# A change to a kernel

A Trainium2 kernel in raw Bass. Each change is traced through the code before it is run; then its result is given, and at the end why.

## The inputs

From the reference program:

~~~python
D_MODEL = 1024
BATCH = 1
SEQ = 1024
DEPTH = 2
N_MIXERS = 2
N_SB = (DEPTH + 1) // 2
N_MLA = DEPTH // 2
HEAD_DIM = 64
N_SB_HEADS = 12
N_MLA_HEADS = 12
MLA_Q_RANK = 768
MLA_KV_RANK = 256
MLA_NOPE = 64
MLA_ROPE = 32
MLA_QK = MLA_NOPE + MLA_ROPE
MLA_V = 64
N_MEM = 256
N_MEM_HEADS = 4
MEM_HEAD_DIM = 64
MEM_Q = N_MEM_HEADS * MEM_HEAD_DIM
MIX_WIDTH = N_SB_HEADS * HEAD_DIM + MEM_Q
SB_IN = 3 * N_SB_HEADS * HEAD_DIM + MEM_Q
MLA_IN = MLA_Q_RANK + MLA_KV_RANK + MLA_ROPE + MEM_Q
D_FF = -(-8 * D_MODEL // (3 * 256)) * 256
Q_BLOCK = 128
ROPE_THETA = 10000.0
EPS = 1e-6
kernel_name = "hybrid_stickbreak_mla_memory_swiglu"
_drawn_inputs = setup_inputs
def setup_inputs(seed: int = 0) -> dict:
    key = jax.random.key(seed)
    ks = iter(jax.random.split(key, 32))
    def w(shape, fan_in, extra=1.0):
        return jax.random.normal(next(ks), shape, jnp.float32) * (fan_in ** -0.5) * extra
    def gain(shape):
        return 1.0 + 0.05 * jax.random.normal(next(ks), shape, jnp.float32)
    res_scale = (2.0 * DEPTH) ** -0.5
    x = jax.random.normal(next(ks), (BATCH, SEQ, D_MODEL), jnp.float32)
    mem = jax.random.normal(next(ks), (BATCH, N_MEM, D_MODEL), jnp.float32)
    offset = jax.random.randint(next(ks), (BATCH, 1), 0, 1024, dtype=jnp.int32)
    positions = offset + jnp.arange(SEQ, dtype=jnp.int32)[None, :]
    return {
        "x": x,
        "mem": mem,
        "positions": positions,
        "ln_attn": gain((DEPTH, D_MODEL)),
        "w_out": w((DEPTH, MIX_WIDTH, D_MODEL), MIX_WIDTH, res_scale),
        "ln_mem": gain((DEPTH, D_MODEL)),
        "w_mem_kv": w((DEPTH, D_MODEL, 2 * MEM_Q), D_MODEL),
        "g_qn_mem": gain((DEPTH, MEM_HEAD_DIM)),
        "g_kn_mem": gain((DEPTH, MEM_HEAD_DIM)),
        "ln_ffn": gain((DEPTH, D_MODEL)),
        "w_ffn_gu": w((DEPTH, D_MODEL, 2 * D_FF), D_MODEL),
        "w_ffn_down": w((DEPTH, D_FF, D_MODEL), D_FF, res_scale),
        "sb_w_in": w((N_SB, D_MODEL, SB_IN), D_MODEL),
        "mla_w_in": w((N_MLA, D_MODEL, MLA_IN), D_MODEL),
        "mla_q_norm": gain((N_MLA, MLA_Q_RANK)),
        "mla_w_q_up": w((N_MLA, MLA_Q_RANK, N_MLA_HEADS * MLA_QK), MLA_Q_RANK),
        "mla_kv_norm": gain((N_MLA, MLA_KV_RANK)),
        "mla_w_kv_up": w((N_MLA, MLA_KV_RANK, N_MLA_HEADS * (MLA_NOPE + MLA_V)), MLA_KV_RANK),
        "mla_g_qn": gain((N_MLA, MLA_QK)),
        "mla_g_kn": gain((N_MLA, MLA_QK)),
    }
def setup_inputs(seed=0):
    import zlib
    import numpy as np
    out = dict(_drawn_inputs(seed))
    spreads = {}
    factors = {'ln_attn': 3.249,
     'ln_mem': 8.0,
     'g_qn_mem': 8.0,
     'g_kn_mem': 8.0,
     'mla_q_norm': 8.0,
     'mla_kv_norm': 8.0,
     'mla_g_qn': 8.0,
     'mla_g_kn': 8.0}
    for name, (base, spread) in spreads.items():
        noise = np.random.default_rng([zlib.crc32(name.encode()), seed]).standard_normal(out[name].shape)
        drawn = base * np.exp(spread * noise) if base else spread * noise
        out[name] = __import__('jax').numpy.asarray(drawn.astype(out[name].dtype))
    for name, factor in factors.items():
        out[name] = (out[name] * factor).astype(out[name].dtype)
    return out
~~~

## The kernel

This version passes the check below. Parts that the changes do not touch are left out, as marked.

~~~python
from contextlib import ExitStack
import concourse.bass as bass
import numpy as np
from concourse import mybir
P = 128
F32 = mybir.dt.float32
F32R = mybir.dt.float32r
I32 = mybir.dt.int32
ALU = mybir.AluOpType
ACT = mybir.ActivationFunctionType
AX = mybir.AxisListType.X
D = 1024
S = 1024
ND, NS = D // P, S // P
HALF = 512
DEPTH = 2
HD = 64
# ... lines 18 to 20 left out
QK = NOPE + ROPE
Q_RANK, KV_RANK = 768, 256
MEM, MEM_HEADS = 256, 4
MEM_Q = MEM_HEADS * HD
FF = 2816
NF = FF // P
# ... lines 27 to 30 left out
BASE = 16512
HT_AT = BASE
CONST_AT = HT_AT + 2 * ND * S * 4
WORK_AT = CONST_AT + 5 * 1024
X_AT = 229344 - NS * D * 4
class Memory:
    def __init__(self, nc, at, end):
        self.nc, self.at, self.end = nc, at, end
# ... lines 39 to 44 left out
class Phase(ExitStack):
# ... lines 46 to 48 left out
    def semaphore(self, name):
# ... lines 50 to 56 left out
def as_f32(ap):
    return ap.bitcast(F32)
def product3(pe, out, l_hi, l_lo, r_hi, r_lo, first, last):
    pe.matmul(out, l_hi, r_hi, start=first, stop=False, skip_group_check=True)
    pe.matmul(out, l_hi, r_lo, start=False, stop=False, skip_group_check=True)
    return pe.matmul(out, l_lo, r_hi, start=False, stop=last, skip_group_check=True)
def make_constants(nc, k):
    with Phase(nc) as ctx:
        made = ctx.semaphore("const_made")
# ... lines 66 to 92 left out
def project_and_swiglu(nc, tag, k, x, x_dram, x_att, a_dram, ot_dram, w_out, gain, w_gu, w_down, ht, psum, store_to):
    KB = 1024
    def place(name, at, shape, dtype=F32, base=WORK_AT, end=X_AT):
        return Memory(nc, base + int(at * KB), end)(f"{tag}_{name}", shape, dtype)
    NH = ND // 2
    NU = NF
# ... lines 99 to 108 left out
    b11, b21, b22, b12 = (place(n, at, [P, NH, HALF]) for n, at in (("b11", 0), ("b21", 8), ("b22", 28), ("b12", 74)))
    t2 = [place(f"t2_{c}", at, [P, HALF]) for c, at in enumerate((100, 102, 104.5, 82))]
# ... lines 111 to 113 left out
    s1, s2, s3, s4 = (place(f"s{n + 1}", 64 + 2 * n, [P, NH, P]) for n in range(4))
    p1, u2, u3, u4 = (place(n, at, [P, HALF]) for n, at in (("p1", 16), ("u2", 18), ("u3", 80), ("u4", 82)))
    cs = [place(f"c{q}", 72 + 2 * q, [P, HALF]) for q in range(4)]
    gate = [place(f"gate{q}", 2 * q, [P, HALF]) for q in range(4)]
    hid = place("hid", 8, [P, 2, S])
    def operand(name, at, base, end):
        return {h: place(f"{name}_{h}", at + 8 * (h == "lo"), [P, NH, HALF], F32R, base, end) for h in ("hi", "lo")}
    B11, B21, T2, T1 = (operand(n, 16 * i, HT_AT, CONST_AT) for i, n in enumerate(("B11", "B21", "T2", "T1")))
# ... lines 122 to 133 stand in the diff
    mix_bank = lambda n: n if n < 8 else n - 8
    evac_bank = lambda g, m: m % 4 if g == 0 else 2 + m % 5
    TURNS = (0, 4, 1, 5, 2, 6, 3, 7)
    def b_raw(g, c):
        return ((b11, b21), (b12, b22))[g][c // NH][:, c % NH, :]
    def stationary(n, s):
        first, second = slice(0, P), slice(P, 2 * P)
        return (raw[s][:, 0:NH, first], raw[s][:, NH:ND, first], s2[:], s1[:], s3[:], s4[:], raw[s][:, NH:ND, second])[n]
    PRODUCTS = 7
    FROM_S = {2: 2, 3: 1, 4: 3, 5: 4}
    FREED = {1: 1, 2: 2, 3: 3, 4: 5, 5: 6, 6: 7}
    C_READY = (1, 5, 6, 7)
    C_AT = (0, 3, 1, 2)
    QUARTERS = ((0, 0), (0, 1), (1, 0), (1, 1))
    LAST = NU - 1
    def hidden(q):
        fq, h = QUARTERS[q]
        return hid[:, fq, h * HALF:(h + 1) * HALF]
    with Phase(nc) as ctx:
        sem = lambda n: ctx.semaphore(f"{tag}_{n}")
        x_in = [sem(f"x_in{t}") for t in range(NS)]
        w_in, o_in = [sem(f"w_in{s}") for s in range(2)], [sem(f"o_in{s}") for s in range(3)]
        (g_in, w_hi_done, w_lo_done, o_hi_done, o_lo_done, w_used, made, mixed, squared, root, inverse, normed, turned,
         b_raw_done, b_hi, b_lo, t1_made, t2_made, t3_made, t4_made, x_out) = (
            sem(n) for n in ("g_in", "w_hi_done", "w_lo_done", "o_hi_done", "o_lo_done", "w_used", "made", "mixed",
                             "squared", "root", "inverse", "normed", "turned", "b_raw_done", "b_hi", "b_lo", "t1_made",
                             "t2_made", "t3_made", "t4_made", "x_out"))
        gu_in = [sem(f"gu_in{s}") for s in range(2)]
# ... lines 162 to 218 stand in the diff
                sp.dma_start(w_raw[c % 2][:], w_out[c * P:(c + 1) * P, :]).then_inc(w_in[c % 2], 16)
                if c >= 3:
# ... lines 221 to 231 left out
            for t in range(6, NS):
                sp.wait_ge(mixed, 2 * (t + 1))
                sp.dma_start(x_att[t * P:(t + 1) * P, :], x[:, t, :]).then_inc(x_out, 16)
# ... lines 235 to 237 left out
            load_gu(0, 1)
# ... lines 239 to 270 stand in the diff
                u = 2 * i + b
                a11, a12 = stationary(0, b), stationary(1, b)
                a21, a22 = raw[b][:, 0:NH, P:2 * P], stationary(6, b)
                pool.wait_ge(gu_in[b], 16 * (i + 1))
                for n, (out, left, right, op) in enumerate(((s1, a21, a22, ALU.add), (s2, s1[:], a11, ALU.subtract),
                                                            (s3, a11, a21, ALU.subtract), (s4, a12, s2[:], ALU.subtract))):
                    if n == 0 and not first:
                        pool.wait_ge(op_lo_done, PRODUCTS * (u - 1) + 4)
                    if n == 1:
                        pool.wait_ge(s_made, 4 * u + 1)
                    if n == 2 and not first:
                        pool.wait_ge(op_lo_done, PRODUCTS * (u - 1) + 5)
                    if n == 3:
                        pool.wait_ge(s_made, 4 * u + 2)
# ... lines 285 to 304 stand in the diff
            pool.wait_ge(w_used, 7)
            sums(0, 0, True)
            pool.wait_ge(t2_made, NH)
            for c in range(NH):
                pool.wait_ge(t1_made, c + 1)
                pool.tensor_tensor(b12[:, c, :], b22[:, c, :], b12[:, c, :], ALU.subtract).then_inc(t3_made, 1)
                pool.wait_ge(t2_made, c + 1)
# ... lines 312 to 318 stand in the diff
                u = 2 * i + b
# ... lines 320 to 323 left out
                if not first:
                    act.wait_ge(product_made, PRODUCTS * (u - 1) + n + 1)
# ... lines 326 to 337 left out
            def unit(i, b, first, last):
                following = (i, 1) if b == 0 else (i + 1, 0)
                first_product(i, b, first and b == 0)
                for n in range(PRODUCTS):
                    if not (last and b == 1):
                        upper_op(*following, n)
                    if b == 0 and n in (1, 4, 5, 6):
                        silu(i, (1, 4, 5, 6).index(n), first)
# ... lines 346 to 363 stand in the diff
                    act.wait_ge(squared, t)
                act.activation(junk[:], x[:, t, :], ACT.Square, accum_out=ss[:, t:t + 1]).then_inc(squared, 1)
            def deviations(g):
                act.wait_ge(squared, 4 * (g + 1))
                act.activation(std[:, four(g)], ss[:, four(g)], ACT.Sqrt, bias=k["eps"][:, 0:1],
                               scale=1.0 / D).then_inc(root, 1)
# ... lines 370 to 430 left out
            for n in range(PRODUCTS):
                upper_op(0, 1, n)
                if n in silu_after:
                    silu(0, silu_after.index(n), True)
            unit(0, 1, True, False)
# ... lines 436 to 442 stand in the diff
                for t in tiles:
                    dve.wait_ge(x_in[t], 16)
                    for half in range(2):
                        n, cols = 2 * t + half, slice(half * HALF, (half + 1) * HALF)
                        dve.wait_ge(made, n + 1)
                        dve.tensor_tensor(x[:, t, cols], psum[mix_bank(n)][:], x[:, t, cols], ALU.add).then_inc(mixed, 1)
# ... lines 449 to 458 left out
                dve.tensor_tensor(op["lo"][:, c, :], src, as_f32(op["hi"][:, c, :]), ALU.subtract).then_inc(b_lo, 1)
# ... lines 460 to 471 left out
            def unit(i, b, first, last, lowers=True):
                u = 2 * i + b
                following = (i, 1) if b == 0 else (i + 1, 0)
                for n in range(PRODUCTS):
# ... lines 476 to 491 left out
                    elif n == 5:
                        free(i, b, 1, first)
                        combine(cs[1], psum[5], u4, ALU.add)
                    elif n == 6:
                        free(i, b, 2, first)
                        dve.wait_ge(combined, PRODUCTS * u + 4)
# ... lines 498 to 516 stand in the diff
                                  ALU.subtract).then_inc(o_lo_done, 1)
            mix((0, 1, 2, 3))
# ... lines 519 to 544 left out
            for n in range(2, PRODUCTS):
# ... lines 546 to 558 left out
                else:
                    dve.wait_ge(combined, 4)
# ... lines 561 to 564 left out
                lower_op(0, 1, n)
            unit(0, 1, True, False)
# ... lines 567 to 590 stand in the diff
                u = 2 * i + b
                pe.wait_ge(op_lo_done, PRODUCTS * u + n + 1)
                if not first:
                    if n == 0:
                        pe.wait_ge(p1_done, u)
                    else:
                        pe.wait_ge(combined, PRODUCTS * (u - 1) + FREED[n])
                for c in range(NH):
                    if first:
                        pe.wait_ge(b_lo, 4 * n + c + 1)
                    last = product3(pe, psum[n][:], op_hi[n][:, c, :], op_lo[n][:, c, :],
                                    moving[n]["hi"][:, c, :], moving[n]["lo"][:, c, :], c == 0, c == NH - 1)
                last.then_inc(product_made, 1)
            def step(i, first, last):
# ... lines 605 to 629 stand in the diff
                pe.wait_ge(normed, 4 * (g + 1))
                if g == 0:
# ... lines 632 to 645 left out
            for wave, ns in enumerate((range(8), range(8, 12), range(12, 16))):
                for c in range(ND):
                    pe.wait_ge(w_lo_done, c + 1)
                    pe.wait_ge(o_lo_done, c + 1)
                    for n in ns:
# ... lines 651 to 653 left out
                        cols, rows = slice(half * HALF, (half + 1) * HALF), slice(t * P, (t + 1) * P)
# ... lines 655 to 668 left out
            for n in range(2, PRODUCTS):
                product(0, 0, n, True)
            for n in range(PRODUCTS):
                product(0, 1, n)
# ... lines 673 to 679 stand in the diff
                 query_scale=None):
        self.nc, self.k, self.jobs, self.causal, self.ring = nc, k, jobs, causal, ring
        self.keys_of, self.blocks_of, self.scores, self.values, self.store = keys_of, blocks_of, scores, values, store
# ... lines 683 to 694 left out
        (self.scores_made, self.raw_max, self.nmax_done, self.exp_done, self.inv_done, self.rows_done,
         self.turned, self.hi_done, self.split_done, self.pv_made, self.tmp_done, self.out_done) = (
            ctx.semaphore(f"{tag}_{n}") for n in (
                "scores_made", "raw_max", "nmax_done", "exp_done", "inv_done", "rows_done", "turned",
                "hi_done", "split_done", "pv_made", "tmp_done", "out_done"))
        self.stored = [ctx.semaphore(f"{tag}_stored{s}") for s in range(2)]
        self.ns, self.nj = 4 * len(jobs), len(jobs)
        self.first = [sum(blocks_of(half) for _, half in jobs[:n]) for n in range(len(jobs) + 1)]
# ... lines 703 to 706 left out
        steps, made, exps, inverses, rows = [], 0, 0, 0, 0
# ... lines 708 to 754 left out
        step = ("V",) + self.of(tau)
# ... lines 756 to 876 left out
    def sync(self, sp, turn=0):
        for n, (h, half) in enumerate(self.jobs):
            sp.wait_ge(self.out_done, 1 + turn * self.nj + n + 1)
            sp.dma_start(self.store(h, half, turn), self.o_out[n % 2][:]).then_inc(self.stored[n % 2], 16)
    def finish(self, sp, turns=1):
# ... lines 882 to 887 left out
def memory_heads(nc, tag, k, x, x_dram, ln, mem_dram, ln_mem, w_kv, g_q, g_k, w_q, ht, psum, ot_dram, ahead):
    KB = 1024
    def place(name, at, shape, dtype=F32):
        return Memory(nc, WORK_AT + at * KB, X_AT)(f"{tag}_{name}", shape, dtype)
    NM = MEM // P
    NKH, NQH = NM * MEM_HEADS, NS * MEM_HEADS
    QG = NQH // 2
# ... lines 895 to 921 left out
        sem = lambda n: ctx.semaphore(f"{tag}_{n}")
# ... lines 923 to 1062 left out
                    dve.scalar_tensor_tensor(ht["lo"][:, c, group(g)], psum[n % 4][:], gcol[:, c:c + 1],
                                             as_f32(ht["hi"][:, c, group(g)]), ALU.mult, ALU.subtract).then_inc(lo_done, 1)
# ... lines 1065 to 1093 left out
                dve.scalar_tensor_tensor(mt["lo"][:, c, :], psum[c % 4][:, 0:MEM], mcol[:, c:c + 1],
                                         as_f32(mt["hi"][:, c, :]), ALU.mult, ALU.subtract).then_inc(m_lo, 1)
# ... lines 1096 to 1197 left out
        at = Attend(nc, ctx, f"{tag}a", mem, psum, k, jobs, lambda tile: MEM, lambda half: MEM // P, False, scores,
                    lambda h, j: v[:, j, h, :],
                    lambda h, half, turn: ot_dram[SB_Q + h * HD:SB_Q + (h + 1) * HD, half * HALF:(half + 1) * HALF],
                    mem, 4, psum["pair"], plan=[8]+[min(32,8+2*(t+1)) for t in range(16)], extras=ahead.extras)
# ... lines 1202 to 1224 left out
        self.raw, self.hi, self.lo, self.sources, self.extras = raw, hi, lo, sources, extras
# ... lines 1226 to 1259 left out
    rows = w_in_dram.rearrange("(c p) n -> p c n", p=P)
# ... lines 1261 to 1263 left out
    out_bank, bank = psum[6], psum[7]
# ... lines 1265 to 1267 left out
    NC = len(chained)
# ... lines 1269 to 1281 left out
        sem = lambda n: ctx.semaphore(f"{tag}_{n}")
# ... lines 1283 to 1290 left out
        stored = [sem(f"stored{s}") for s in range(2)]
# ... lines 1292 to 1311 left out
            def store(g):
                for n, c in enumerate((1, 0)):
                    sp.wait_ge(out_done, 2 * g + n + 1)
                    row = g * P if c else (g + 1) * P - P
                    sp.dma_start(ot_dram[bass.ds(row, P), c * HALF:(c + 1) * HALF], o_out[n][:]).then_inc(stored[n], 16)
# ... lines 1317 to 1338 left out
            def step(t, g, last):
                if t < NB:
                    f = first_col[t]
                    pool.wait_ge(run_hi_done, NB * g + t + 1)
                    wait(pool, sums_made, g, NB, t - NR + 3)
                    pool.tensor_tensor(run_lo[t % NR][:, f:HALF], run[t % NR][:, f:HALF],
                                       as_f32(run_hi[t % NR][:, f:HALF]), ALU.subtract).then_inc(run_split, 1)
                if not last:
                    for i, c in LOWER.get(t, ()):
                        lower(i, c, g + 2)
# ... lines 1349 to 1382 left out
            def step(t, g, last):
                if t < NB:
                    f, s = first_col[t], soft[t % NA]
                    act.wait_ge(abs_done, NB * g + t + 1)
                    act.activation(s[:, f:HALF], s[:, f:HALF], ACT.Exp, scale=-1.0).then_inc(exp_done, 1)
                if exists(t + 1, g, last):
                    magnitude(t + 1, g)
                if t < NB:
                    act.wait_ge(exp_done, NB * g + t + 1)
                    act.activation(s[:, f:HALF], s[:, f:HALF], ACT.Ln, bias=1.0).then_inc(soft_done, 1)
                b = t - LAG_U
                if exists(b, g, last):
                    f = first_col[b % NB]
                    act.wait_ge(sums_made, NB * g + b + 1)
                    wait(act, pv_made, g, NB, b - NW + 1)
                    act.activation(wt[b % NW][:, f:HALF], psum[b % NZ][:, f:HALF], ACT.Exp).then_inc(weight_done, 1)
                beside(t, g, last)
# ... lines 1400 to 1468 left out
            def step(t, g, last):
                if t < NB:
                    f, r = first_col[t], run[t % NR]
                    dve.wait_ge(soft_done, NB * g + t + 1)
                    wait(dve, run_split, g, NB, t - NR + 1)
                    dve.scalar_tensor_tensor(r[:, f:HALF], psum[t % NZ][:, f:HALF], 0.0,
                                             soft[t % NA][:, f:HALF], ALU.max, ALU.add).then_inc(sp_done, 1)
                b = t - 1
                if exists(b, g, last):
                    f, r = first_col[b % NB], run[b % NR]
                    if b % NB in chained:
                        dve.wait_ge(run_added, NC * g + n_chained[b % NB] - (NC if b < 0 else 0))
                    else:
                        dve.wait_ge(sp_done, NB * g + b + 1)
                    wait(dve, sums_made, g, NB, b - NR + 3)
                    dve.tensor_copy(run_hi[b % NR][:, f:HALF], r[:, f:HALF]).then_inc(run_hi_done, 1)
                if t in chained:
                    fn, r = first_col[t - 2], run[t % NR]
                    dve.wait_ge(sp_done, NB * g + t + 1)
                    dve.tensor_tensor(r[:, fn:HALF], r[:, fn:HALF], run[(t - 2) % NR][:, fn:HALF],
                                      ALU.add).then_inc(run_added, 1)
                b = t - LAG_PV + 0
                if b % NB in END and exists(b, g, last):
                    n = END[b % NB]
                    dve.wait_ge(pv_made, NB * g + b + 1)
                    wait(dve, stored[n], g, 16, -16 if b < 0 else 0)
                    dve.tensor_copy(o_out[n][:], out_bank[:]).then_inc(out_done, 1)
                beside(t, g, last)
# ... lines 1497 to 1603 left out
def latent_inputs(nc, tag, k, w_dram, q_gain, kv_gain, positions, g_q, g_k, ht, cq, ckv, table, k_rot, k_ss, at, psum, wk):
    H = ROPE // 2
    NQ, NK, KVW = Q_RANK // P, KV_RANK // P, KV_RANK + ROPE
    PW = Q_RANK // 2
# ... lines 1608 to 1622 left out
    rows = w_dram.rearrange("(c p) n -> c p n", p=P)
# ... lines 1624 to 1626 left out
        sem = lambda n: ctx.semaphore(f"{tag}_{n}")
# ... lines 1628 to 1685 left out
                    dve.scalar_tensor_tensor(dst["lo"][:, c, cols], psum[6 + n % 2][:], gcol[:, col:col + 1],
                                             as_f32(dst["hi"][:, c, cols]), ALU.mult, ALU.subtract).then_inc(lo_done, 1)
# ... lines 1688 to 1820 left out
def latent_heads(nc, tag, k, w_q_up, w_kv_up, g_k, cq, ckv, table, k_rot, k_ss, at, psum, ot_dram):
# ... lines 1822 to 1824 left out
    G, HT, H = NS * 2, NS // 2, ROPE // 2
# ... lines 1826 to 1860 left out
    with Phase(nc) as ctx:
# ... lines 1862 to 1873 left out
        sem = lambda n: ctx.semaphore(f"{tag}_{n}")
# ... lines 1875 to 1883 left out
        bank = psum[7]
# ... lines 1885 to 1936 left out
                pool.tensor_tensor(wk["lo"][:], wk_raw[:], as_f32(wk["hi"][:]), ALU.subtract).then_inc(wk_lo, 1)
# ... lines 1938 to 1959 left out
                pool.tensor_tensor(qt["lo"][:, h, columns(half)], q32[:, h, columns(half)], as_f32(qt["hi"][:, h, columns(half)]), ALU.subtract).then_inc(q_split, 1)
            def step(what, g):
                kind, n = what.split()[0], what.split()[-1]
                if kind == "ksq":
                    square_keys(int(n), g)
                elif kind == "krot":
                    rotate_keys(int(n), g)
                elif kind == "qlo":
                    lower_scaled(int(n), g)
                elif kind == "wq":
                    lower_queries(int(n), g + 1)
                elif kind == "wk":
                    lower_keys(g + 1)
                elif kind == "v0":
                    lower_values(0, 2 * g)
                elif kind == "v1":
                    lower_values(1, 2 * g - 1)
# ... lines 1977 to 2124 left out
                    dve.scalar_tensor_tensor(kt["lo"][:, h, cols], bank_of(what, g)[:], gcol[:, 0:1],
                                             as_f32(kt["hi"][:, h, cols]), ALU.mult, ALU.subtract).then_inc(k_split, 1)
# ... lines 2127 to 2137 left out
        def _(pe):
# ... lines 2139 to 2161 left out
            def prepare(pe, what, g):
                kind, n = what.split()[0], what.split()[1:]
                if kind == "kv":
# ... lines 2165 to 2168 left out
                    for i in range(2):
                        out, rows = bank_of(what, g)[:, i * 2 * P:(i + 1) * 2 * P], slice((2 * u + i) * P, (2 * u + i + 1) * P)
# ... lines 2171 to 2174 left out
                elif kind == "q":
                    u, part = int(n[0]), int(n[1])
# ... lines 2177 to 2225 left out
def build(nc, a, out):
    with ExitStack() as ctx:
        banks = ctx.enter_context(nc.psum_tensor("banks", [P, 8, HALF], F32))
        psum = {b: banks[:, b, :] for b in range(8)}
        psum["pair"] = [banks[:, 2 * i:2 * i + 2, :].rearrange("p a b -> p (a b)") for i in range(2)]
# ... lines 2231 to 2237 stand in the diff
        k["eps"] = mem("eps", [P, 1])
# ... lines 2239 to 2297 left out
~~~

## The check

Each version is built for the chip and then run in the instruction-level simulator with its race detector on. The run must end, and the outputs must be finite and agree with the reference within bounds. A version can fail by a data race, a semaphore race, a deadlock, NaN or inf, wrong values, a read of memory that it has not written, or a refusal by the build. The simulator fills memory that was never written with NaN and refuses most reads of bytes that still belong to an earlier tile.

## Change 1, to the kernel above

~~~diff
--- before.py
+++ after.py
@@ -122,12 +122,21 @@
     T3 = operand("T3", 84, WORK_AT, X_AT)
     B22, T4 = (operand(n, 16 * i, X_AT, X_AT + 32 * KB) for i, n in enumerate(("B22", "T4")))
     moving = [B11, B21, T2, T1, T3, B22, T4]
-    a_raw = [place(f"a_raw{e}", 18 * e, [P, HALF], F32, HT_AT, CONST_AT) for e in range(2)]
-    dn_raw = [place(f"dn_raw{e}", 18 * e + 2, [P, D], F32, HT_AT, CONST_AT) for e in range(2)]
-    a_hi, a_lo = ([place(f"a_{h}{e}", 18 * e + at, [P, HALF], F32R, HT_AT, CONST_AT) for e in range(2)]
-                  for h, at in (("hi", 6), ("lo", 8)))
-    dn_hi, dn_lo = ([place(f"dn_{h}{e}", 18 * e + at, [P, D], F32R, HT_AT, CONST_AT) for e in range(2)]
-                    for h, at in (("hi", 10), ("lo", 14)))
+    NC = NU // 2
+    LEFT = ("a11", "a12", "a22", "s1", "s2", "s3", "s4")
+    DOWN = (("a11", "b11"), ("a12", "b21"), ("s4", "b22"), ("s1", "t1"), ("s2", "t2"), ("s3", "t3"), ("a22", "t4"))
+    HELD_AT = {"b11": "b11", "b21": "b21", "b22": "b22", "b12": "b12", "t1": "b11", "t2": "b11", "t3": "b22", "t4": "b11"}
+    NDOWN, RING = NC * len(DOWN), 4
+    mixed_hid = {n: place(f"mixed_{n}", at, [P, HALF]) for n, at in (("s1", 100), ("s2", 102), ("s4", 104.5))}
+    a_raw = [place(f"a_raw{r}", 20 + 2 * r, [P, HALF]) for r in range(RING)]
+    A_AT, W_AT = (64, 68, 44, 48), (28, 32, 36, 40)
+    a_hi, a_lo = ([place(f"a_{h}{r}", A_AT[r] + at, [P, HALF], F32R) for r in range(RING)] for h, at in (("hi", 0), ("lo", 2)))
+    wd_hi, wd_lo = ([place(f"wd_{h}{r}", W_AT[r] + at, [P, HALF], F32R) for r in range(RING)] for h, at in (("hi", 0), ("lo", 2)))
+    in_ht = lambda n, i, slot: place(f"{n}_{i}", 2 * slot, [P, HALF], F32, HT_AT, CONST_AT)
+    held = {"b11": [in_ht("d11", i, i) for i in range(NC)], "b21": [in_ht("d21", i, NC + i) for i in range(NC)],
+            "b22": [in_ht("d22", i, 2 * NC + i) for i in range(NC - 1)] + [place("d22_10", 94, [P, HALF])],
+            "b12": [place(f"d12_{i}", 52 + 2 * i if i < 6 else 84 + 2 * (i - 6), [P, HALF]) for i in range(NC)]}
+    d1 = [place(f"d1_{m}", at, [P, HALF]) for m, at in enumerate((96, 98, 16, 18))]
     gu_rows = w_gu.rearrange("(c p) f -> p c f", p=P)
     outs = [(t, n) for t in range(NS) for n in range(D // HALF)]
     four = lambda g: slice(4 * g, 4 * g + 4)
@@ -162,57 +171,95 @@
         s_made, op_hi_done, op_lo_done, product_made, p1_done, combined, silu_done, hid_done = (
             sem(n) for n in ("s_made", "op_hi_done", "op_lo_done", "product_made", "p1_done", "combined", "silu_done",
                              "hid_done"))
-        hid_out = [sem(f"hid_out{fq}") for fq in range(2)]
-        a_in, dn_in, x_back = [sem(f"a_in{e}") for e in range(2)], [sem(f"dn_in{e}") for e in range(2)], sem("x_back")
-        a_hi_done, a_lo_done, dn_hi_done, dn_lo_done, dn_used, dn_made, added, stored = (
-            sem(n) for n in ("a_hi_done", "a_lo_done", "dn_hi_done", "dn_lo_done", "dn_used", "dn_made", "added", "stored"))
+        left_out = {n: sem(f"left_out_{n}") for n in LEFT}
+        a_in, x_back = [sem(f"a_in{r}") for r in range(RING)], sem("x_back")
+        d_in = {n: [sem(f"{n}_in{r}") for r in range(RING)] for n in ("b11", "b21", "b22", "b12")}
+        sheared, a_hi_done, a_lo_done, wd_hi_done, wd_lo_done, dn_used, dn_made, d1_done, added, stored = (
+            sem(n) for n in ("sheared", "a_hi_done", "a_lo_done", "wd_hi_done", "wd_lo_done", "dn_used", "dn_made", "d1_done",
+                             "added", "stored"))
+        summed = {n: sem(f"{n}_summed") for n in ("t1", "t2", "t3", "t4")}
         block = ctx.enter_context(nc.Block())
         def pairs(eng, step):
             step(0, True, False)
             with eng.Fori(1, NU // 2 - 1) as i:
                 step(i, False, False)
             step(NU // 2 - 1, False, True)
-        def down_chunks(eng, step):
-            for h in range(2):
-                for e in range(2):
-                    step(h, 0, e)
-                with eng.Fori(1, NF // 2 - 1) as i:
-                    for e in range(2):
-                        step(h, i, e)
-                for e in range(2):
-                    step(h, NF // 2 - 1, e)
-        def opens(i):
-            return isinstance(i, int) and i == 0
-        def closes(i):
-            return isinstance(i, int) and i == NF // 2 - 1
+        quarter = lambda r, c: (slice(4 * r, 4 * r + 4), slice(c * HALF, (c + 1) * HALF))
+        ADDS = ((("x", 0, 0),), (("x", 0, 0),), (("x", 0, 1),), (("x", 0, 1), ("x", 1, 1)), (("u",), ("ux", 0, 1)),
+                (("u",), ("ux", 1, 0), ("ux", 1, 1)), (("x-", 1, 0),))
+        order_of_adds = [(p, m, n) for p, ops in enumerate(ADDS) for m in range(4) for n in range(len(ops))]
+        nth_add = {key: n + 1 for n, key in enumerate(order_of_adds)}
+        last_read = lambda p, m: nth_add[p, m, max(n for n, op in enumerate(ADDS[p]) if op[0] != "ux")]
+        def before(p, m, n):
+            what = ADDS[p][n]
+            if what[0] == "ux":
+                return nth_add[p, m, 0]
+            same = [nth_add[q, m, i] for q, ops in enumerate(ADDS[:p]) for i, op in enumerate(ops)
+                    if op[1:] == what[1:] and (what[0] == "u") == (op[0] == "u")]
+            return max(same, default=0)
+        def wait_used(eng, g):
+            p, i = divmod(g, NC)
+            if i == NC - 1:
+                eng.wait_ge(dn_made, 4 * (p + 1))
+            else:
+                eng.wait_ge(dn_used, (NC - 1) * p + i + 1)
         @block.sync
         def _(sp):
             def load_gu(i, b):
                 sp.dma_start(raw[b][:], gu_rows[:, :, bass.ds(i * 2 * P + b * FF, 2 * P)]).then_inc(gu_in[b], 16)
+            def keep(name, i):
+                src = mixed_hid[name][:] if name in mixed_hid else hidden({"a11": 0, "a12": 2, "a22": 3, "s3": 1}[name])
+                sp.dma_start(a_dram[bass.ds(i * P + LEFT.index(name) * NC * P, P), :], src).then_inc(left_out[name], 16)
+            def keep_plain(i, n):
+                sp.wait_ge(hid_done, 4 * i + (1, 2, 4)[n])
+                keep(("a11", "a22", "a12")[n], i)
+            def keep_sheared(i, n):
+                sp.wait_ge(sheared, 4 * i + n + 1)
+                keep(("s1", "s3", "s2", "s4")[n], i)
             def step(i, first, last):
                 if not last:
-                    for b in range(2):
-                        sp.wait_ge(op_lo_done, PRODUCTS * (2 * i + b + 1))
-                        load_gu(i + 1, b)
-                for fq, n in enumerate((3, 4)):
-                    sp.wait_ge(hid_done, 4 * i + n)
-                    sp.dma_start(a_dram[bass.ds((2 * i + fq) * P, P), :], hid[:, fq, :]).then_inc(hid_out[fq], 16)
-            def load_down(h, i, e):
-                n = NF * h + 2 * i + e
-                if h or not opens(i):
-                    sp.wait_ge(a_lo_done, n - 1)
-                    sp.wait_ge(dn_lo_done, n - 1)
-                else:
-                    sp.wait_ge(product_made, PRODUCTS * LAST + 2 + e)
-                if closes(i) and h == 0 and e == 0:
-                    for fq in range(2):
-                        sp.wait_ge(hid_out[fq], 16 * (NU // 2))
-                sp.dma_start(a_raw[e][:], a_dram[bass.ds((2 * i + e) * P, P), h * HALF:(h + 1) * HALF]).then_inc(a_in[e], 16)
-                sp.dma_start(dn_raw[e][:], w_down[bass.ds((2 * i + e) * P, P), :]).then_inc(dn_in[e], 16)
-            def store(h):
-                for t in range(4 * h, 4 * h + 4):
-                    sp.wait_ge(added, 2 * (t + 1))
-                    sp.dma_start(store_to[t * P:(t + 1) * P, :], x[:, t, :]).then_inc(stored, 16)
+                    sp.wait_ge(op_lo_done, PRODUCTS * (2 * i + 1))
+                    load_gu(i + 1, 0)
+                if not first:
+                    for n in range(4):
+                        keep_sheared(i - 1, n)
+                if not last:
+                    sp.wait_ge(op_lo_done, PRODUCTS * (2 * i + 2))
+                    load_gu(i + 1, 1)
+                    for n in range(3):
+                        keep_plain(i, n)
+            def load_left(g):
+                p, i = divmod(g, NC)
+                name = DOWN[p][0]
+                if g >= RING:
+                    sp.wait_ge(a_lo_done, g - RING + 1)
+                sp.wait_ge(left_out[name], 16 * (i + 1) + (16 if name in ("s1", "s2", "s3", "s4") else 0))
+                sp.dma_start(a_raw[g % RING][:], a_dram[(LEFT.index(name) * NC + i) * P:(LEFT.index(name) * NC + i + 1) * P, :]
+                             ).then_inc(a_in[g % RING], 16)
+            def load_right(name, i):
+                r, c = int(name[1]) - 1, int(name[2]) - 1
+                sp.dma_start(held[name][i][:], w_down[(2 * i + r) * P:(2 * i + r + 1) * P, c * HALF:(c + 1) * HALF]
+                             ).then_inc(d_in[name][i % RING], 16)
+            def load_down(g):
+                p, i = divmod(g, NC)
+                load_left(g)
+                if p < 3:
+                    if g >= RING:
+                        sp.wait_ge(wd_hi_done, g - RING + 1)
+                    load_right(DOWN[p][1], i)
+                if p in (1, 2) and (g - NC) % 2 == 0:
+                    j = (g - NC) // 2
+                    if j >= RING:
+                        sp.wait_ge(summed["t1"], j - RING + 1)
+                    load_right("b12", j)
+            def store(r, c, p, n):
+                rows, cols = quarter(r, c)
+                for m in range(4):
+                    t = 4 * r + m
+                    sp.wait_ge(added, nth_add[p, m, n])
+                    sp.dma_start(store_to[t * P:(t + 1) * P, cols], x[:, t, cols]).then_inc(stored, 16)
+            for name in ("s1", "s2", "s3", "s4"):
+                sp.sem_inc(left_out[name], 16)
             for c in range(ND):
                 if c >= 2:
                     sp.wait_ge(w_lo_done, c - 1)
@@ -239,32 +286,29 @@
             step(0, True, False)
             with sp.Fori(1, NU // 2 - 1) as i:
                 step(i, False, False)
-            for fq in range(2):
-                sp.wait_ge(hid_out[fq], 16 * (NU // 2 - 1))
-            for e in range(2):
-                load_down(0, 0, e)
-            step(NU // 2 - 1, False, True)
+            step(NC - 1, False, True)
+            sp.wait_ge(op_lo_done, PRODUCTS * (LAST + 1))
+            sp.wait_ge(product_made, PRODUCTS * LAST + 2)
+            for g in range(RING):
+                load_down(g)
             sp.wait_ge(product_made, PRODUCTS * (LAST + 1))
-            for t in range(NS):
-                sp.dma_start(x[:, t, :], x_att[t * P:(t + 1) * P, :]).then_inc(x_back, 16)
-            with sp.Fori(1, NF // 2 - 1) as i:
-                for e in range(2):
-                    load_down(0, i, e)
-            for e in range(2):
-                load_down(0, NF // 2 - 1, e)
-            for e in range(2):
-                load_down(1, 0, e)
-            with sp.Fori(1, 4) as i:
-                for e in range(2):
-                    load_down(1, i, e)
-            store(0)
-            with sp.Fori(4, NF // 2 - 1) as i:
-                for e in range(2):
-                    load_down(1, i, e)
-            for e in range(2):
-                load_down(1, NF // 2 - 1, e)
-            store(1)
-            sp.wait_ge(stored, 16 * NS)
+            for g in range(RING, NDOWN):
+                if g == 6:
+                    keep_plain(NC - 1, 0)
+                if g in (8, 10):
+                    keep_plain(NC - 1, g // 2 - 3)
+                if g in (13, 15, 17, 19):
+                    keep_sheared(NC - 1, (g - 13) // 2)
+                load_down(g)
+                if 5 <= g < 5 + NS:
+                    sp.dma_start(x[:, g - 5, :], x_att[(g - 5) * P:(g - 4) * P, :]).then_inc(x_back, 16)
+                if g == 3 * NC + 2:
+                    store(0, 0, 1, 0)
+                if g == 6 * NC:
+                    store(0, 1, 4, 1)
+            store(1, 1, 5, 2)
+            store(1, 0, 6, 0)
+            sp.wait_ge(stored, 16 * 4 * 4)
         @block.gpsimd
         def _(pool):
             def sums(i, b, first):
@@ -285,20 +329,41 @@
                         if not first:
                             pool.wait_ge(op_lo_done, PRODUCTS * (u - 1) + 6)
                     pool.tensor_tensor(out[:], left, right, op).then_inc(s_made, 1)
+            def shear(i, n, first):
+                a11, a21, a12, a22 = (hidden(q)[:] for q in range(4))
+                name, out, left, right, op = (("s1", mixed_hid["s1"][:], a21, a22, ALU.add),
+                                              ("s3", a21, a11, a21, ALU.subtract),
+                                              ("s2", mixed_hid["s2"][:], mixed_hid["s1"][:], a11, ALU.subtract),
+                                              ("s4", mixed_hid["s4"][:], a12, mixed_hid["s2"][:], ALU.subtract))[n]
+                if n == 0:
+                    pool.wait_ge(hid_done, 4 * i + 4)
+                if n >= 2:
+                    pool.wait_ge(sheared, 4 * i + (1, 3)[n - 2])
+                if name in mixed_hid:
+                    pool.wait_ge(left_out[name], 16 * i + 16)
+                pool.tensor_tensor(out, left, right, op).then_inc(sheared, 1)
+            def hide(i, n, first):
+                q = C_AT[n]
+                pool.wait_ge(combined, PRODUCTS * (2 * i + 1) + C_READY[n])
+                pool.wait_ge(silu_done, 4 * i + n + 1)
+                if not first:
+                    name = ("a11", "s3", "a12", "a22")[q]
+                    pool.wait_ge(left_out[name], 16 * i + (16 if name == "s3" else 0))
+                pool.tensor_tensor(hidden(q), cs[q][:], gate[q][:], ALU.mult).then_inc(hid_done, 1)
             def step(i, first, last):
                 sums(i, 1, False)
+                if not first:
+                    for n in range(4):
+                        shear(i - 1, n, first)
                 if not last:
                     sums(i + 1, 0, False)
-                for n, q in enumerate(C_AT):
-                    pool.wait_ge(combined, PRODUCTS * (2 * i + 1) + C_READY[n])
-                    pool.wait_ge(silu_done, 4 * i + n + 1)
-                    if not first:
-                        pool.wait_ge(hid_out[QUARTERS[q][0]], 16 * i)
-                    pool.tensor_tensor(hidden(q), cs[q][:], gate[q][:], ALU.mult).then_inc(hid_done, 1)
-            def lower_down(h, i, e):
-                n = NF * h + 2 * i + e
-                pool.wait_ge(dn_hi_done, n + 1)
-                pool.tensor_tensor(dn_lo[e][:], dn_raw[e][:], as_f32(dn_hi[e][:]), ALU.subtract).then_inc(dn_lo_done, 1)
+                    for n in range(4):
+                        hide(i, n, first)
+            def lower_right(g):
+                p, i = divmod(g, NC)
+                pool.wait_ge(wd_hi_done, g + 1)
+                pool.tensor_tensor(wd_lo[g % RING][:], held[HELD_AT[DOWN[p][1]]][i][:], as_f32(wd_hi[g % RING][:]),
+                                   ALU.subtract).then_inc(wd_lo_done, 1)
             for c in range(ND):
                 pool.wait_ge(w_hi_done, c + 1)
                 pool.tensor_tensor(w_lo[c][:], w_raw[c % 2][:], as_f32(w_hi[c][:]), ALU.subtract).then_inc(w_lo_done, 1)
@@ -312,7 +377,15 @@
                 pool.wait_ge(b_lo, 8)
                 pool.tensor_tensor(b21[:, c, :], t2[c][:], b21[:, c, :], ALU.subtract).then_inc(t4_made, 1)
             pairs(pool, step)
-            down_chunks(pool, lower_down)
+            lower_right(0)
+            for n in range(4):
+                lower_right(n + 1)
+                hide(NC - 1, n, False)
+            for n in range(4):
+                lower_right(n + 5)
+                shear(NC - 1, n, False)
+            for g in range(9, NDOWN):
+                lower_right(g)
         @block.scalar
         def _(act):
             def upper_op(i, b, n, first=False):
@@ -346,18 +419,27 @@
             def step(i, first, last):
                 for b in range(2):
                     unit(i, b, first, last)
-            def upper_down(h, i, e):
-                n = NF * h + 2 * i + e
-                act.wait_ge(a_in[e], 16 * (NF // 2 * h + i + 1))
-                if h and opens(i) and e:
-                    act.wait_ge(dn_made, 8)
-                elif h and not opens(i):
-                    act.wait_ge(dn_used, n - 2)
-                elif h or not opens(i):
-                    act.wait_ge(dn_used, n - 1)
-                act.activation(a_hi[e][:], a_raw[e][:], ACT.Copy).then_inc(a_hi_done, 1)
-                act.wait_ge(dn_in[e], 16 * (NF // 2 * h + i + 1))
-                act.activation(dn_hi[e][:], dn_raw[e][:], ACT.Copy).then_inc(dn_hi_done, 1)
+            def upper_down(g):
+                p, i = divmod(g, NC)
+                name = DOWN[p][1]
+                act.wait_ge(a_in[g % RING], 16 * (g // RING + 1))
+                if g >= RING:
+                    wait_used(act, g - RING)
+                elif g == 0:
+                    act.wait_ge(op_lo_done, PRODUCTS * (LAST + 1))
+                elif g == 2:
+                    act.wait_ge(product_made, PRODUCTS * LAST + 4)
+                act.activation(a_hi[g % RING][:], a_raw[g % RING][:], ACT.Copy).then_inc(a_hi_done, 1)
+                if p < 3:
+                    act.wait_ge(d_in[name][i % RING], 16 * (i // RING + 1))
+                else:
+                    act.wait_ge(summed[name], i + 1)
+                act.activation(wd_hi[g % RING][:], held[HELD_AT[name]][i][:], ACT.Copy).then_inc(wd_hi_done, 1)
+            def keep_first(m):
+                act.wait_ge(added, nth_add[0, m, 0])
+                if m == 0:
+                    act.wait_ge(combined, PRODUCTS * (LAST + 1))
+                act.activation(d1[m][:], psum[m][:], ACT.Copy).then_inc(d1_done, 1)
             def squares(t):
                 act.wait_ge(mixed, 2 * (t + 1))
                 if t:
@@ -436,7 +518,10 @@
             with act.Fori(1, NU // 2 - 1) as i:
                 step(i, False, False)
             step(NU // 2 - 1, False, True)
-            down_chunks(act, upper_down)
+            for g in range(NDOWN):
+                upper_down(g)
+                if NC + RING <= g < NC + RING + 4:
+                    keep_first(g - NC - RING)
         @block.vector
         def _(dve):
             def mix(tiles):
@@ -498,19 +583,50 @@
                         combine(cs[2], u3, psum[6], ALU.subtract)
                     if not (last and b == 1):
                         lower_op(*following, n)
+                    elif n == 5:
+                        lower_left(0)
+                        lower_left(1)
             def step(i, first, last):
                 for b in range(2):
                     unit(i, b, first, last)
-            def lower_down(h, i, e):
-                n = NF * h + 2 * i + e
-                dve.wait_ge(a_hi_done, n + 1)
-                dve.tensor_tensor(a_lo[e][:], a_raw[e][:], as_f32(a_hi[e][:]), ALU.subtract).then_inc(a_lo_done, 1)
-            def add(h, banks):
-                for n in banks:
-                    t, half = 4 * h + n // 2, n % 2
-                    cols = slice(half * HALF, (half + 1) * HALF)
-                    dve.wait_ge(dn_made, 8 * h + n + 1)
-                    dve.tensor_tensor(x[:, t, cols], psum[n][:], x[:, t, cols], ALU.add).then_inc(added, 1)
+            def lower_left(g):
+                dve.wait_ge(a_hi_done, g + 1)
+                dve.tensor_tensor(a_lo[g % RING][:], a_raw[g % RING][:], as_f32(a_hi[g % RING][:]),
+                                  ALU.subtract).then_inc(a_lo_done, 1)
+            def total(name, i):
+                b11, b21, b22, b12 = (held[n][i][:] for n in ("b11", "b21", "b22", "b12"))
+                if name == "t1":
+                    dve.wait_ge(d_in["b12"][i % RING], 16 * (i // RING + 1))
+                    dve.wait_ge(wd_lo_done, i + 1)
+                    dve.tensor_tensor(b11, b12, b11, ALU.subtract).then_inc(summed["t1"], 1)
+                elif name == "t2":
+                    dve.wait_ge(wd_lo_done, 3 * NC + i + 1)
+                    dve.tensor_tensor(b11, b22, b11, ALU.subtract).then_inc(summed["t2"], 1)
+                elif name == "t3":
+                    dve.tensor_tensor(b22, b22, b12, ALU.subtract).then_inc(summed["t3"], 1)
+                else:
+                    dve.wait_ge(wd_lo_done, 4 * NC + i + 1)
+                    dve.tensor_tensor(b11, b11, b21, ALU.subtract).then_inc(summed["t4"], 1)
+            def add(p, m):
+                bank = psum[4 * (p % 2) + m]
+                dve.wait_ge(dn_made, 4 * p + m + 1)
+                for n, what in enumerate(ADDS[p]):
+                    if before(p, m, n):
+                        dve.wait_ge(added, before(p, m, n))
+                    if what[0] == "u":
+                        if p == 4:
+                            dve.wait_ge(d1_done, m + 1)
+                        ins = dve.tensor_tensor(d1[m][:], bank[:], d1[m][:], ALU.add)
+                    else:
+                        rows, cols = quarter(*what[1:])
+                        part = x[:, rows.start + m, cols]
+                        if what[0] == "x":
+                            ins = dve.tensor_tensor(part, bank[:], part, ALU.add)
+                        elif what[0] == "ux":
+                            ins = dve.tensor_tensor(part, part, d1[m][:], ALU.add)
+                        else:
+                            ins = dve.tensor_tensor(part, part, bank[:], ALU.subtract)
+                    ins.then_inc(added, 1)
             for c in range(ND):
                 dve.wait_ge(o_hi_done, c + 1)
                 dve.tensor_tensor(ot["lo"][:, c, :], o_raw[c % 3][:], as_f32(ot["hi"][:, c, :]),
@@ -567,24 +683,19 @@
             with dve.Fori(1, NU // 2 - 1) as i:
                 step(i, False, False)
             step(NU // 2 - 1, False, True)
-            for e in range(2):
-                lower_down(0, 0, e)
-            with dve.Fori(1, NF // 2 - 1) as i:
-                for e in range(2):
-                    lower_down(0, i, e)
-            for e in range(2):
-                lower_down(0, NF // 2 - 1, e)
-            lower_down(1, 0, 0)
-            dve.wait_ge(x_back, 16 * NS)
-            add(0, range(6))
-            lower_down(1, 0, 1)
-            add(0, (6, 7))
-            with dve.Fori(1, NF // 2 - 1) as i:
-                for e in range(2):
-                    lower_down(1, i, e)
-            for e in range(2):
-                lower_down(1, NF // 2 - 1, e)
-            add(1, range(8))
+            for g in range(NDOWN):
+                p, i = divmod(g, NC)
+                if g >= 2:
+                    lower_left(g)
+                if p and RING <= i < RING + 4:
+                    if g == NC + RING:
+                        dve.wait_ge(x_back, 16 * NS)
+                    add(p - 1, i - RING)
+                for name, at, by in (("t1", 17, 2), ("t2", 35, 1), ("t3", 38, 1), ("t4", 46, 1)):
+                    if at <= g < at + by * NC and (g - at) % by == 0:
+                        total(name, (g - at) // by)
+            for m in range(4):
+                add(len(DOWN) - 1, m)
         @block.tensor
         def _(pe):
             def product(i, b, n, first=False):
@@ -605,25 +716,27 @@
                 for b in range(2):
                     for n in range(PRODUCTS):
                         product(i, b, n)
-            def down(h, i, e):
-                n = NF * h + 2 * i + e
-                pe.wait_ge(a_lo_done, n + 1)
-                pe.wait_ge(dn_lo_done, n + 1)
-                for m in range(8):
-                    t, half = m // 2, m % 2
-                    if opens(i) and e == 0:
-                        if h:
-                            pe.wait_ge(added, m + 1)
-                        elif m == 0:
-                            pe.wait_ge(p1_done, NU)
-                        elif m < 7:
-                            pe.wait_ge(combined, PRODUCTS * LAST + FREED[m])
-                    cols, rows = slice(half * HALF, (half + 1) * HALF), slice(t * P, (t + 1) * P)
-                    last = product3(pe, psum[m][:], a_hi[e][:, rows], a_lo[e][:, rows], dn_hi[e][:, cols],
-                                    dn_lo[e][:, cols], opens(i) and e == 0, closes(i) and e == 1)
-                    if closes(i) and e == 1:
+            def down(g):
+                p, i = divmod(g, NC)
+                pe.wait_ge(a_lo_done, g + 1)
+                pe.wait_ge(wd_lo_done, g + 1)
+                for m in range(4):
+                    if i == 0 and p >= 2:
+                        pe.wait_ge(added, last_read(p - 2, m))
+                        if p == 2:
+                            pe.wait_ge(d1_done, m + 1)
+                    elif g == 0 and m == 0:
+                        pe.wait_ge(p1_done, NU)
+                    elif g == 0:
+                        pe.wait_ge(combined, PRODUCTS * LAST + FREED[m])
+                    elif g == NC and m < 3:
+                        pe.wait_ge(combined, PRODUCTS * LAST + FREED[4 + m])
+                    rows, r = slice(m * P, (m + 1) * P), g % RING
+                    last = product3(pe, psum[4 * (p % 2) + m][:], a_hi[r][:, rows], a_lo[r][:, rows], wd_hi[r][:], wd_lo[r][:],
+                                    i == 0, i == NC - 1)
+                    if i == NC - 1:
                         last.then_inc(dn_made, 1)
-                if not (closes(i) and e == 1):
+                if i < NC - 1:
                     last.then_inc(dn_used, 1)
             def turn(g, m):
                 c = m if g == 0 else TURNS[m]
@@ -673,7 +786,8 @@
             with pe.Fori(1, NU // 2 - 1) as i:
                 step(i, False, False)
             step(NU // 2 - 1, False, True)
-            down_chunks(pe, down)
+            for g in range(NDOWN):
+                down(g)
 class Attend:
     def __init__(self, nc, ctx, tag, mem, psum, k, jobs, keys_of, blocks_of, causal, scores, values, store,
                  rows_mem, ring, score_banks, out_banks=(6, 7), plan=None, extras={}, lag=1, wrap=False, low_mem=None,
@@ -2231,7 +2345,7 @@
         x_mid = nc.dram_tensor("x_mid", (S, D), F32, kind="Internal").ap()
         ot_dram = nc.dram_tensor("attention_out_t", (D, S), F32, kind="Internal").ap()
         x_att = nc.dram_tensor("x_att", (S, D), F32, kind="Internal").ap()
-        a_dram = nc.dram_tensor("hidden_rows", (FF, S), F32, kind="Internal").ap()
+        a_dram = nc.dram_tensor("hidden_rows", (7 * FF // 2, HALF), F32, kind="Internal").ap()
         k, mem = {}, Memory(nc, CONST_AT, WORK_AT)
         for n, dt in (("ident", F32), ("ident_r", F32R), ("strict", F32R), ("causal", F32R), ("upper", F32R), ("lower", F32R)):
             k[n] = mem(n, [P, P], dt)
~~~

### Trace

1. Hunks in order.
- Buffers: `a_raw`/`dn_raw` pairs become rings of four (`a_raw`, `a_hi`, `a_lo`, `wd_hi`, `wd_lo`), plus `mixed_hid`, 44 `held` tiles and `d1`.
- Semaphores: `left_out` (7), `a_in` (4), `d_in` (16), ten counters, `summed` (4); `ADDS`, `before` and `wait_used` are new.
- sync: `keep_plain`, `keep_sheared`, `load_down(g)`, `store`, and a `sem_inc` of 16 on s1..s4.
- gpsimd: `shear`, `hide`, `lower_right`. scalar: `upper_down(g)`, `keep_first`. vector: `lower_left`, `total`, `add`. tensor: `down(g)`, banks `4 * (p % 2) + m`.
- `hidden_rows` becomes (7*FF//2, 512).

2. Algebra. `hidden(q)` gives a11, a21, a12, a22 for q=0..3, with fq as feature and h as token half. The seven products are P1=a11·b11, P2=a12·b21, P3=s4·b22, P5=s1·t1, P6=s2·t2, P7=s3·t3, P4=a22·t4. `ADDS` gives c11=P1+P2, c12=P3+P5+(P1+P6), c22=P5+(P1+P6+P7), c21=(P1+P6+P7)-P4. `total` gives t1=b12-b11, t2=b22-t1, t3=b22-b12, t4=t2-b21. This is Winograd's form with every sign right, so no wrong value comes from here.

3. Sizes. `hidden_rows` has 9856 rows, and 7·11·128=9856. `held` in HT takes 11+11+10=32 slots of 2 KiB, which is 64 KiB, exactly HT. `d22_10` is at 94, d12 at 52..64 and 84..94, d1 at 96, 98, 16 and 18; these are disjoint from each other, the rings, gate, hid and cs. `mixed_s4` ends at 106.5 KiB. WORK_AT=87168 and X_AT=196576 leave 109408 bytes against 109056.

4. Does anything land on live bytes? The declarations of `raw`, `op_hi` and `op_lo` are left out, so the exact layout of 20..64 KiB cannot be read. The guards are visible. SP waits `op_lo_done` 154 and `product_made` 149 before g=0..3, then 154 before g=4. Scalar waits `op_lo_done` 154 at g=0 and `product_made` 151 at g=2. Tiles b11_0..3 lie at 0..8 KiB of HT, inside B11, which only product 0 reads; 149 covers it. b12, d22_10 and `x_back` come after 154. s1..s4 at 64..72 have been read once `op_lo_done` is 154. For the ring slots at 36..52, 151 covers products 0..3; four operands of hi plus lo are 16 KiB, a size that fits, though the placement is unseen.

5. `hid` in the pair loop. `C_AT` makes `hid_done` 1, 2, 3, 4 mean a11, a22, a21, a12, and `keep_plain` waits 1, 2, 4 for a11, a22, a12. In `shear(0)`, s1 waits 16, supplied by `sem_inc`. s3 overwrites a21 after s1 read it. s2 waits `sheared` 1 and s4 waits 3. `hide(1)` waits `left_out["s3"]` 32 (initial 16 plus store 0), and a11, a22, a12 at 16. For i=9, `shear(9)` waits 160, from the eight stores 1..8, store 0 and the initial 16. For i=10 it waits 176. Every reuse sits behind its store.

6. Is the initial `sem_inc` a semaphore race? The Trainium skill's DMA page says a DMA semaphore should be dedicated and be 0 at first DMA use; here it stands at 16. The increment is issued first on sync, and the first s1 DMA can only follow `shear(0)`, which itself waited for that 16. No wait can be met by two different sets of increments. The same holds for `a_in[r]`: load g waits `a_lo_done` g-3, so one load is in flight per slot. `d_in["b12"]` load j waits t1's j-3. Whether a tool objects to a nonzero start is not shown.

7. Deadlock in the loop? SP step i issues gu(i+1,0), then the sheared stores of i-1, then gu(i+1,1), then the plain stores of i. Pool step i runs sums(i,1), shear(i-1), sums(i+1,0), hide(i). Pool's sums(i,1) needs a load from SP step i-1; sums(i+1,0) needs the first load of SP step i, ahead of any store; hide(i) needs stores issued before `keep_plain(i)`. Nothing points backwards.

8. The tail. Vector, in the last unit at n==5, runs `lower_left(0)` and `(1)`. These need scalar's `upper_down(0)` and `(1)`, which need loads after 149 and `op_lo_done` 154, and not the combine at n==6. Pool runs `lower_right(0)`, `lower_right(1)`, then hide(10,0). SP at g=6 waits `hid_done` 41, reachable with g≤1 loaded. At g=10 it waits 44, after `lower_right(4)`, whose load is issued. At g=13 `sheared` 41 needs `lower_right(5)`. At g=19 s4 needs `lower_right(8)`. All are behind SP's position. a11 chunk 10 is read at g=10, and s4 chunk 10 at g=32.

9. Ring reuse. `upper_down(4)` waits `dn_used` 1. At g=14, `wait_used(10)` waits `dn_made` 4. At g=15, g-4=11 waits `dn_used` 11, and p=0 gave 10. The tensor queue waited `a_lo_done` and `wd_lo_done`, so its completion also covers the splits' reads.

10. In-place sums. t1(i) at vector step 17+2i waits b12 and `wd_lo_done` i+1, hence both readers of b11. Scalar needs it at g=33+i; t1(10) comes at 37 against 43. SP's b12 j=4 at g=19 waits t1(0), made at 17. t2(i) at 35+i waits `wd_lo_done` 34+i. t3(i) at 38+i follows t2(i)'s read of b22, and p=2's readers are covered by that wait. t4(i) at 46+i waits 45+i, after t2's use. Consumers at 44+i, 55+i and 66+i come later. No cycle.

11. PSUM. p=0 uses banks 0..3 after `p1_done` 22 and `FREED[1..3]`; p=1 uses 4..6 after `FREED[4..6]`, and bank 7 held no product. `add(0,m)` at 15+m waits `x_back` 128, whose last load is issued at SP g=12, and `dn_made`. `keep_first(m)` reads bank m only after `added`, so scalar and vector never meet there. Tensor at g=22 waits both `added` and `d1_done`. Later, `last_read(p-2,m)` drops only "ux", which does not touch the bank. Each group has its own bank, with start at i==0.

12. Read-after-write on vector: `before` for "ux" waits the "u" of the same m; "x-" waits p=5's `ux` on (1,0), and p=5's "u" waits p=4's. Stores wait the final add of each quarter: p=1, p=4 n=1, p=5 n=2, p=6. `stored` reaches 256. Matmul operands are F32R of 128 and 512 columns, which fit one bank; Pool touches SBUF only.

13. Weighing. No certain fault follows from the printed lines. What is left is the unseen operand layout under ring slots 2 and 3, and the pre-incremented DMA semaphores. The riskiest new access is the in-place t1 over b11, closed by `dve.wait_ge(wd_lo_done, i + 1)`. The forecast is a pass.

Verdict before the run: it passes the check (chance of passing: 83 in 100).

### Result

The version passed the check.

## Why change 1 passed

A near version failed with a data race:

~~~text
PsumBankConflict: PSUM bank conflict (core 0): DVE READ(banks) and the earlier Activation READ(banks) both use PSUM bank 0, partitions 0-31, and nothing orders them: the earlier instruction is Activation instruction #1064 and engine DVE is only synchronized with Activation instructions through #1062.
Prior Instruction I-6853 : ACT Activation wait:S[l0f_combined]>=154 out=[dt.float32@l0f_d1_0_5365_set:[[512, 128], [1, 512]]] in=[dt.float32@banks_set:[[4096, 128], [1, 512]], 0, 1, 0] func=ActivationFunctionType.Copy  update:S[l0f_d1_done]++1
[cut]
~~~

From that version to this one:

~~~diff
--- before.py
+++ after.py
@@ -437,5 +437,5 @@
                 act.activation(wd_hi[g % RING][:], held[HELD_AT[name]][i][:], ACT.Copy).then_inc(wd_hi_done, 1)
             def keep_first(m):
-                act.wait_ge(dn_made, m + 1)
+                act.wait_ge(added, nth_add[0, m, 0])
                 if m == 0:
                     act.wait_ge(combined, PRODUCTS * (LAST + 1))
~~~

The rule, from the message and from the Trainium skill's PSUM page, is that two engines may not access one bank and 32-partition quadrant unordered, even when both only read. After P1, banks 0 to 3 have two readers: `add(0, m)` on Vector and `keep_first(m)` on Scalar.

In the near version both waited for the matmul through `dn_made`, and none of their other waits (`combined` for `keep_first(0)`, `x_back` for Vector) ordered them against each other. The message names Activation #1064, which writes `d1_0` after `combined` 154, so it is `keep_first(0)`. The printed part of the message does not show the Vector instruction, but #1062 fits the `a_hi` copy of `upper_down(15)`, two Activation instructions before `keep_first(0)`; `lower_left(15)` waits for that copy just before Vector runs `add(0, 0)`.

Here `act.wait_ge(added, nth_add[0, m, 0])` asks for `added` m + 1, which is raised when Vector's read of bank m completes, so Scalar reads second. The next users stay behind Scalar: at p == 2 Tensor waits `pe.wait_ge(d1_done, m + 1)` before rewriting the bank, and `add(2, m)` waits `dn_made` 9 + m, which follows that rewrite.

The PSUM page reports the error and mostly wrong data for colliding ScalarE and VectorE reads on trn2. Neither version was run on a chip.

The trace in hindsight. Step 11 decided it: "`keep_first(m)` reads bank m only after `added`, so scalar and vector never meet there", together with Tensor's wait on `d1_done` at g=22. The near version differs only in the first of these, the wait on `added`; Tensor's wait on `d1_done` is the same in both.

Step 4 rested partly on the left-out layout of `raw`, `op_hi` and `op_lo`. Step 6 left open whether a DMA semaphore started at 16 is objected to. The pass settles both for the simulator and checker only. Step 13 named the in-place t1 as riskiest, while the near run broke at the bank that step 11 had closed.

To carry over. When a change gives one PSUM bank a second reader on another engine, check that one reader waits for the other's completion, since a shared wait on the matmul orders neither. Then check that the bank's next writer waits for the last reader.
